# A change to a kernel

A Trainium2 kernel in Tile. Each change is traced through the code before it is run; then its result is given, and at the end why.

## The inputs

From the reference program:

~~~python
D_MODEL = 1024
BATCH = 1
SEQ = 512
DEPTH = 2
DEC_BATCH = 1
DEC_SEQ = 256
PAST_LEN = 128
GRID_W = 64
HEAD_DIM = 64
D_FF = 2752
NORM_EPS = 1e-6
ROPE_THETA = 10000.0
Q_BLOCK = 128
NA_HEADS = 8
NA_WIN_ROWS = 8
NA_WIN_COLS = 16
MLA_HEADS = 8
MLA_Q_RANK = 384
MLA_KV_RANK = 256
MLA_NOPE_DIM = 64
MLA_ROPE_DIM = 32
MLA_V_DIM = 64
GQA_HEADS = 16
GQA_KV_HEADS = 4
N_EVEN = (DEPTH + 1) // 2
N_ODD = DEPTH // 2
NA_WIDTH = NA_HEADS * HEAD_DIM
AB_IN_WIDTH = 3 * NA_WIDTH + MLA_Q_RANK + MLA_KV_RANK + MLA_ROPE_DIM
AB_OUT_WIDTH = NA_WIDTH + MLA_HEADS * MLA_V_DIM
C_OUT_WIDTH = GQA_HEADS * HEAD_DIM
C_IN_WIDTH = C_OUT_WIDTH + 2 * GQA_KV_HEADS * HEAD_DIM
kernel_name = "hybrid_grid_encoder_na_mla_gqa"
_drawn_inputs = setup_inputs
def setup_inputs(seed: int = 0) -> dict:
    key = jax.random.key(seed)
    ks = jax.random.split(key, 24)
    def dense(k, shape, fan_in):
        return jax.random.normal(k, shape, jnp.float32) * (fan_in ** -0.5)
    def gain(k, shape):
        return 1.0 + 0.02 * jax.random.normal(k, shape, jnp.float32)
    return {
        "x_prompt": jax.random.normal(ks[0], (BATCH, SEQ, D_MODEL), jnp.float32),
        "x_sample": jax.random.normal(ks[1], (DEC_BATCH, DEC_SEQ, D_MODEL), jnp.float32),
        "norm_ffn1": gain(ks[2], (DEPTH, D_MODEL)),
        "ffn1_wg": dense(ks[3], (DEPTH, D_MODEL, D_FF), D_MODEL),
        "ffn1_wu": dense(ks[4], (DEPTH, D_MODEL, D_FF), D_MODEL),
        "ffn1_wd": dense(ks[5], (DEPTH, D_FF, D_MODEL), D_FF),
        "norm_mix": gain(ks[6], (DEPTH, D_MODEL)),
        "ab_w_in": dense(ks[7], (N_EVEN, D_MODEL, AB_IN_WIDTH), D_MODEL),
        "ab_na_bias": 0.02 * jax.random.normal(ks[8], (N_EVEN, NA_HEADS, 2 * NA_WIN_ROWS - 1, 2 * NA_WIN_COLS - 1), jnp.float32),
        "ab_q_norm": gain(ks[9], (N_EVEN, MLA_Q_RANK)),
        "ab_w_uq": dense(ks[10], (N_EVEN, MLA_Q_RANK, MLA_HEADS * (MLA_NOPE_DIM + MLA_ROPE_DIM)), MLA_Q_RANK),
        "ab_kv_norm": gain(ks[11], (N_EVEN, MLA_KV_RANK)),
        "ab_w_ukv": dense(ks[12], (N_EVEN, MLA_KV_RANK, MLA_HEADS * (MLA_NOPE_DIM + MLA_V_DIM)), MLA_KV_RANK),
        "ab_w_out": dense(ks[13], (N_EVEN, AB_OUT_WIDTH, D_MODEL), AB_OUT_WIDTH),
        "c_w_in": dense(ks[14], (N_ODD, D_MODEL, C_IN_WIDTH), D_MODEL),
        "c_q_norm": gain(ks[15], (N_ODD, HEAD_DIM)),
        "c_k_norm": gain(ks[16], (N_ODD, HEAD_DIM)),
        "c_w_out": dense(ks[17], (N_ODD, C_OUT_WIDTH, D_MODEL), C_OUT_WIDTH),
        "norm_ffn2": gain(ks[18], (DEPTH, D_MODEL)),
        "ffn2_wg": dense(ks[19], (DEPTH, D_MODEL, D_FF), D_MODEL),
        "ffn2_wu": dense(ks[20], (DEPTH, D_MODEL, D_FF), D_MODEL),
        "ffn2_wd": dense(ks[21], (DEPTH, D_FF, D_MODEL), D_FF),
        "final_norm": gain(ks[22], (D_MODEL,)),
    }
def setup_inputs(seed=0):
    import zlib
    import numpy as np
    out = dict(_drawn_inputs(seed))
    spreads = {}
    factors = {'norm_ffn1': 4.479,
     'norm_mix': 8.0,
     'ab_na_bias': 8.0,
     'ab_q_norm': 8.0,
     'ab_kv_norm': 8.0,
     'c_q_norm': 8.0,
     'c_k_norm': 8.0,
     'norm_ffn2': 5.111,
     'final_norm': 2.825}
    for name, (base, spread) in spreads.items():
        noise = np.random.default_rng([zlib.crc32(name.encode()), seed]).standard_normal(out[name].shape)
        drawn = base * np.exp(spread * noise) if base else spread * noise
        out[name] = __import__('jax').numpy.asarray(drawn.astype(out[name].dtype))
    for name, factor in factors.items():
        out[name] = (out[name] * factor).astype(out[name].dtype)
    return out
~~~

## The kernel

This version passes the check below. Parts that the changes do not touch are left out, as marked.

~~~python
from collections import deque
from contextlib import ExitStack
import numpy as np
import concourse.bass as bass
import concourse.tile as tile
from concourse import mybir
from concourse.masks import make_identity
F32 = mybir.dt.float32
F32R = mybir.dt.float32r
AF = mybir.ActivationFunctionType
ALU = mybir.AluOpType
AX = mybir.AxisListType
E = mybir.EngineType
NOSYNC = mybir.DependencyInfo(mybir.DependencyClass.NoSync, mybir.DependencyReason.DATA)
P = 128
D = 1024
KT = D // P
DFF = 2752
NP_, NS = 512, 256
T = NP_ + NS
# ... lines 21 to 23 left out
HD = 64
NAH, MH, GH, GKV = 8, 8, 16, 4
QR, KVR, ROPE = 384, 256, 32
MD = HD + ROPE
BP, BS = 63, 127
TH = T // 2
HALVES = (slice(0, TH), slice(TH, T))
NEG = -1e30
def f32(ap):
    return ap.bitcast(F32)
# ... lines 34 to 47 left out
        self.k, self.pool, self.tag, self.bufs = k, pool, tag, bufs
        self.todo, self.raw, self.ready = deque(), deque(), deque()
# ... lines 50 to 52 left out
    def entry(self, load, prepare):
        self.todo.append((load, prepare))
    def fetch(self, n):
        while len(self.raw) < n and len(self.raw) < len(self.todo):
            self.raw.append(self.todo[len(self.raw)][0]())
# ... lines 58 to 61 left out
    def get(self, ahead=0):
        self.prefetch(1 + ahead)
        return self.ready.popleft()
# ... lines 65 to 88 left out
class Kernel:
    def __init__(self, tc, ctx, I):
        self.tc, self.nc, self.ctx, self.I = tc, tc.nc, ctx, I
        nc = self.nc
        self.const = ctx.enter_context(tc.tile_pool(name="const", bufs=1))
        self.dram = ctx.enter_context(tc.tile_pool(name="dram", bufs=1, space=bass.MemoryType.DRAM))
# ... lines 95 to 107 left out
        self.wp = ctx.enter_context(tc.tile_pool(name="w", bufs=3))
        self.gu = Weights(self, self.wp, "gu", 4)
# ... lines 110 to 112 left out
    def pool(self, name, bufs=1, side="left", **kw):
        return self.tc.tile_pool(name=name, bufs=bufs, side=side, reuse_waits="tile", **kw)
    def psum_pool(self, name, bufs=1):
        return self.tc.tile_pool(name=name, bufs=bufs, space=bass.MemoryType.PSUM, reuse_waits="tile")
    def other(self):
        return "left" if self.side == "right" else "right"
    def load_weight(self, parts, rows, n):
        raw = self.wp.tile([P, 1024], F32, tag="raw", name="raw")
        for view, src in parts(raw):
            self.nc.sync.dma_start(out=view, in_=src)
        return raw
    def split_weight(self, pool, tag, bufs, raw, rows, n):
        nc = self.nc
        hi = pool.tile([P, 1024], F32R, tag=tag + "h", name=tag + "h", bufs=bufs)
        lo = pool.tile([P, 1024], F32R, tag=tag + "l", name=tag + "l", bufs=bufs)
# ... lines 128 to 132 left out
        nc.scalar.copy(out=h, in_=r)
# ... lines 134 to 142 left out
    def open_next(self, kind, first=False):
        self.hpool = ExitStack()
        p = self.hpool.enter_context(self.pool("hp", side=self.side))
        if kind == "f":
            self.comb = {n: [p.tile([P, KT // 2, TH], F32R, name=f"{n}{q}") for q in "hl"] for n in ("b11", "b21")}
# ... lines 148 to 151 left out
    def open_x(self, first=False):
# ... lines 153 to 156 left out
        self.ss = p.tile([P, T], F32, name="ss")
# ... lines 158 to 160 left out
    def load_x(self, src, psum, stage, gain):
        nc = self.nc
        raws, g = [], None
# ... lines 164 to 171 left out
        for i, raw in enumerate(raws):
            c = slice(i * P, (i + 1) * P)
            for half in range(2):
                ps = psum.tile([P, 512], F32, tag="ps", name="ps")
# ... lines 176 to 186 left out
                self.norm_half(0, psum.tile([P, 512], F32, tag="ps", name="ps"), g)
# ... lines 188 to 193 left out
    def raw_stats(self, stage, raw, i):
        if i == 0:
            self.ms = self.const.tile([P, TT], F32, tag="ms", name="ms", bufs=2)
        sq = stage.tile([P, D], F32, name="xsq")
        self.nc.scalar.activation(out=sq, in_=raw, func=AF.Square, accum_out=self.ms[:, i:i + 1])
    def rstd(self, ms, a=0, b=TT, src=None):
        nc = self.nc
        nc.vector.tensor_scalar(out=ms[:, a:b], in0=ms[:, a:b] if src is None else src, scalar1=1.0 / D, scalar2=EPS, op0=ALU.mult, op1=ALU.add)
        nc.gpsimd.tensor_tensor(out=self.rc[:, a:b], in0=ms[:, a:b], in1=self.expo[:, a:b], op=ALU.pow)
    def spread(self, j, gain, q):
        nc = self.nc
        x, h, l = (t[:, j, HALVES[q]] for t in (self.x, self.h, self.l))
        nc.scalar.activation(out=h, in_=x, func=AF.Copy, scale=gain[:, j:j + 1])
        nc.vector.scalar_tensor_tensor(out=l, in0=x, scalar=gain[:, j:j + 1], in1=f32(h), op0=ALU.mult, op1=ALU.subtract)
        self.square(j, q)
    def square(self, j, q):
        nc = self.nc
        c = HALVES[q]
        if j == 0:
            nc.scalar.activation(out=self.ss[:, c], in_=self.x[:, j, c], func=AF.Square)
# ... lines 214 to 221 stand in the diff
        nc = self.nc
        rr = self.rstd_rows(q, ps)
        x = self.xn[q]
        for j in range(KT):
            nc.vector.scalar_tensor_tensor(out=x[:, j], in0=self.x[:, j, HALVES[q]], scalar=gain[:, j:j + 1], in1=rr,
                                           op0=ALU.mult, op1=ALU.mult)
            if j % 2:
                n, m = f"b{j // 4 + 1}{q + 1}", j % 4
                hi, lo = (t[:, m - 1:m + 1] for t in self.comb[n])
                nc.scalar.copy(out=hi, in_=x[:, j - 1:j + 1])
                nc.vector.tensor_tensor(out=lo, in0=x[:, j - 1:j + 1], in1=f32(hi), op=ALU.subtract)
    def combine(self, n, out, a, b):
        nc = self.nc
        nc.vector.tensor_tensor(out=out, in0=a, in1=b, op=ALU.subtract)
        hi, lo = self.comb[n]
        nc.scalar.copy(out=hi, in_=out)
        nc.vector.tensor_tensor(out=lo, in0=out, in1=f32(hi), op=ALU.subtract)
    def rstd_cols(self, ps, tiles=range(TT), exact=True):
# ... lines 240 to 242 left out
            sh = self.xp.tile([P, T], F32R, tag="sq", name="ssh", bufs=2)
            sl = self.xp.tile([P, T], F32R, tag="sq", name="ssl", bufs=2)
# ... lines 245 to 255 left out
    def rstd_rows(self, q, ps):
# ... lines 257 to 262 left out
        nc.vector.tensor_tensor(out=rl, in0=rc, in1=f32(rh), op=ALU.subtract)
        ident = self.ident.rearrange("p (o c) -> p o c", o=1).broadcast_to([P, n, P])
        for m, r in enumerate((rh, rl)):
            d = self.xp.tile([P, n, P], F32R, tag="sq", name="diag", bufs=2)
            nc.vector.tensor_tensor(out=d, in0=ident, in1=f32(r).rearrange("p (t o) -> p t o", o=1).broadcast_to([P, n, P]), op=ALU.mult)
            nc.tensor.matmul(ps[:, :TH], self.onesr, d.rearrange("p t c -> p (t c)"), start=m == 0, stop=m == 1)
        return ps[:, :TH]
    def gains(self, name, row):
        g = self.const.tile([P, KT], F32, name=f"g_{name}_{row}")
        with self.nc.allow_non_contiguous_dma(reason="a small vector onto partitions"):
            self.nc.sync.dma_start(out=g, in_=self.I[name][row].rearrange("(j p) -> p j", p=P))
        return g
    NS = 20
# ... lines 276 to 281 stand in the diff
        cols = lambda w, t: w.rearrange("(k p) f -> p k f", p=P)[:, :, t * P:(t + 1) * P]
        def both(raw, ws=(wg, wu)):
            r = raw.rearrange("p (k s c) -> p k s c", k=KT, s=2)
            return [(r[:, :, s, :], w.rearrange("(k p) f -> p k f", p=P)[:, :, nf * P:]) for s, w in enumerate(ws)]
        whole = lambda src: lambda raw: [(raw.rearrange("p (k c) -> p k c", k=KT), src)]
        for w in (wg, wu):
            self.gu.plan(whole(cols(w, self.NS)), P, 1024)
        self.gu.plan(both, P, 1024)
        for t in range(self.NS):
            self.plan_up(F, t, [whole(cols(w, t)) for w in (wg, wu)])
        F.tq = [self.dram.tile([7, P, 2, TH], F32, name=f"tq{n}_{q}") for q in range(self.NS // 4)]
        F.rest = [self.dram.tile([P, T], F32, name=f"rest{n}_{q}") for q in range(2)]
        F.wd = wd
        for i in self.DOWN:
            if i == 0:
                self.plan_rest(wd)
                continue
            for q in range(self.NS // 4):
# ... lines 300 to 329 stand in the diff
    def load_block(self, tile, F, q, a, b):
        for m, src in enumerate(self.down_block(F.wd, q, a, b)):
            self.nc.sync.dma_start(out=tile[:, 512 * m:512 * m + 512], in_=src)
        return tile
    def plan_down(self, F, i, q):
        nc = self.nc
        tt = nc.vector.tensor_tensor
        new = lambda: self.wp.tile([P, 1024], F32, tag="raw", name="raw")
        def stash(which, a, b):
            t = F.stash.tile([P, 1024], F32, name=f"{which}{q}")
# ... lines 340 to 356 stand in the diff
            def load():
                if q < 2:
                    stash("A", 1, 1)
# ... lines 360 to 374 stand in the diff
        self.gu.plan(lambda raw: [(raw[:64, :], wd[a + P:, :]), (raw[64:, :], wd[a + P:, :])], P, -64)
    def mm3h(self, out, wh, wl, xh, xl, start, stop, more=False):
        nc = self.nc
        pairs = [(wh, xh), (wh, xl)] + ([(wl, xh)] if wl is not None else [])
        for n, (w, x) in enumerate(pairs):
            mm = nc.tensor.matmul(out, w, x, start=start and n == 0, stop=stop and n == len(pairs) - 1, skip_group_check=more)
        self.last_mm = mm.ins
    def ffn(self, n, gain, kind, done, after, final, jobs):
# ... lines 383 to 388 stand in the diff
            with ExitStack() as cb:
                p = cb.enter_context(self.pool("combb", side=other))
                for m in ("b22", "t1", "t2", "t3"):
                    self.comb[m] = [p.tile([P, KT // 2, TH], F32R, name=f"{m}{q}") for q in "hl"]
                self.comb["b12"] = [p.tile([P, KT // 2, TH], F32R, tag=f"bt{q}", name=f"b12{q}") for q in "hl"]
                psp = cb.enter_context(self.psum_pool("fps", 8))
                self.ffn_up(F, p, psp, gain)
            self.hpool.close()
            if kind == "final":
                self.open_x()
                final = self.open_final(ctx, final)
            else:
                self.open_next(kind)
            self.ffn_down(F, ctx, done, after, final, jobs)
    def ffn_up(self, F, cpool, psp, gain):
        nc = self.nc
        x = self.xn
        psum = lambda: psp.tile([P, 512], F32, tag="ps", name="ps")
        comb = self.comb
        lo, hi = slice(0, KT // 2), slice(KT // 2, KT)
        us = [self.gu.get(2 - i) for i in range(3)]
        with ExitStack() as cx:
            ep = cx.enter_context(self.pool("rest", side=self.side))
            for q in range(2):
                half = lambda name: ep.tile([P, TH], F32, name=name)
                pss = []
                for i, (wh, wl) in enumerate(us):
                    ps = psum()
                    pss.append(ps)
                    for k in range(KT):
                        w = slice(k * P, (k + 1) * P)
                        bh, bl = (t[:, k % 4] for t in comb[f"b{k // 4 + 1}{q + 1}"])
# ... lines 421 to 426 left out
                nc.scalar.activation(out=g, in_=pss[0][:, :TH], func=AF.Silu)
                nc.vector.tensor_tensor(out=act, in0=pss[1][:, :TH], in1=g, op=ALU.mult)
                nc.sync.dma_start(out=F.rest[0][:, HALVES[q]], in_=act)
                g, act, u2 = half("rg2"), half("ract2"), half("ru2")
                nc.scalar.activation(out=g[:64], in_=pss[2][:64, :TH], func=AF.Silu)
                nc.vector.tensor_copy(out=u2[64:], in_=pss[2][64:, :TH])
                nc.scalar.copy(out=u2[:64], in_=u2[64:])
                nc.vector.tensor_tensor(out=act[:64], in0=g[:64], in1=u2[:64], op=ALU.mult)
                nc.sync.dma_start(out=F.rest[1][:64, HALVES[q]], in_=act[:64])
                if q == 0:
                    b = lambda i, j: x[j - 1][:, (lo, hi)[i - 1]]
# ... lines 438 to 440 left out
        comb["t4"] = [cpool.tile([P, KT // 2, TH], F32R, tag=f"bt{q}", name=f"t4{q}") for q in "hl"]
        self.combine("t4", x[0][:, hi], x[0][:, hi], x[1][:, hi])
        self.xpool.close()
# ... lines 444 to 497 stand in the diff
        tu = self.tu
        def load(src, n):
            t = ring.tile([P, T], F32, tag="traw", name="traw", bufs=2)
            if n == T:
                nc.sync.dma_start(out=t.rearrange("p (m c) -> p m c", m=2), in_=src)
            elif n > 0:
                nc.sync.dma_start(out=t[:, :n], in_=src)
            else:
                for a in (0, 64):
                    nc.sync.dma_start(out=t[a:a + 64, :-n], in_=src)
            return t
        def split(t, n):
            th = ring.tile([P, T], F32R, tag="th", name="th", bufs=2)
            tl = ring.tile([P, T], F32R, tag="tl", name="tl", bufs=2)
            nc.scalar.copy(out=th[:, :n], in_=t[:, :n])
            nc.vector.tensor_tensor(out=tl[:, :n], in0=t[:, :n], in1=f32(th[:, :n]), op=ALU.subtract)
            return th, tl
        rests = 0
        for i in self.DOWN + (0,):
            if i == 0:
# ... lines 518 to 520 left out
                tu.entry(lambda c=c: load(F.rest[1][:64, c], -TH), lambda t: split(t, TH))
            else:
                for q in range(self.NS // 4):
                    tu.entry(lambda i=i, q=q: load(F.tq[q][self.TROW[i]], T), lambda t: split(t, T))
    ADDS = {1: [(0, 0)], 4: [(1, 0)], 5: [(1, 1), (0, 1)], 2: [(0, 0)], 6: [(0, 1)], 7: [(1, 1), (1, 0)], 3: [(0, 1)]}
    def ffn_down(self, F, ctx, done, after, final, jobs):
        nc = self.nc
        gu, tu, x = self.gu, self.tu, self.x
        NQ = self.NS // 4
        F.stash = ctx.enter_context(self.pool("stash", side=self.other()))
        F.A, F.C = {}, {}
        misc = ctx.enter_context(self.pool("misc", side=self.other())).tile([P, T], F32, name="misc") if jobs else None
        psp = ctx.enter_context(self.psum_pool("dps", 2))
        new = lambda tag: psp.tile([P, 1024], F32, tag=tag, name=tag)
        for j in range(KT):
            nc.sync.dma_start(out=x[:, j], in_=self.xscr[j])
        def add(ps, js, c, w=TH, per=512):
            n = len(js)
            v = ps.rearrange("p (b c) -> p b c", c=per)[:, :n, :w]
            xs = x[:, js[0]:js[0] + n, c]
# ... lines 541 to 556 stand in the diff
            if q and final is not None:
                for i in range(TT // 2, TT):
                    ps = new("x")
                    c = slice(i * P - TH, i * P - TH + P)
                    for j in range(KT):
                        w, o = slice(j * P, (j + 1) * P), ps[:, j * P:(j + 1) * P]
                        self.mm3h(o, wh[:, w], wl[:, w], ah[:, c], al[:, c], True, False)
                        self.mm3h(o, sh[:, w], None, bh[:, c], bl[:, c], False, True)
                    add(ps, range(KT), slice(i * P, (i + 1) * P), P, P)
                    final(i, new("y"))
                return
            for j0 in range(0, KT, 2):
                ps = new("x")
                for j in (j0, j0 + 1):
                    w, o = slice(j * P, (j + 1) * P), ps[:, (j - j0) * 512:(j - j0) * 512 + TH]
                    self.mm3h(o, wh[:, w], wl[:, w], ah[:, :TH], al[:, :TH], True, False)
                    self.mm3h(o, sh[:, w], None, bh[:, :TH], bl[:, :TH], False, True)
                add(ps, (j0, j0 + 1), HALVES[q])
                if done is not None:
# ... lines 576 to 581 stand in the diff
                continue
            banks = chain if i in (1, 6, 7) else [new("y" if i == 3 else "x") for _ in range(2)]
            for q in product(i, banks, i not in (6, 7)):
                if i == 3:
                    if final is not None and q > 0 and q < 4:
# ... lines 587 to 594 stand in the diff
        p = ctx.enter_context(self.pool("fin", side=self.side))
        gb = p.tile([P, D], F32, name="gb")
        nc.sync.dma_start(out=gb, in_=self.I["final_norm"].rearrange("(o d) -> o d", o=1).broadcast_to([P, D]))
        ms = p.tile([P, TT], F32, name="fms")
        def leave(i, ps):
            for j in range(KT):
                nc.tensor.transpose(ps[:, j * P:(j + 1) * P], self.x[:, j, i * P:(i + 1) * P], self.ident)
            y = p.tile([P, D], F32, tag="y", name="y", bufs=3)
            sq = p.tile([P, D], F32, tag="ysq", name="ysq", bufs=2)
            nc.scalar.activation(out=sq, in_=ps, func=AF.Square, accum_out=ms[:, i:i + 1])
            self.rstd(ms, i, i + 1)
            nc.vector.tensor_tensor(out=y, in0=ps, in1=gb, op=ALU.mult)
            for c in (slice(0, 512), slice(512, 1024)):
# ... lines 608 to 622 left out
    def proj(self, i, us, n, out, k0=0, k1=KT):
        nc = self.nc
        s = slice(i * P, (i + 1) * P)
        for k in range(k0, k1):
            wh, wl = us[k // 4]
# ... lines 628 to 636 left out
        return self.pj.tile([P, 512], F32, tag=self.tq_tag, name="tq", bufs=1)
# ... lines 638 to 664 left out
    def proj_chunks(self, groups, age, first=False):
        for group in groups:
            us = {}
            for pair in range(3):
                for c, (n, post, key) in enumerate(group):
# ... lines 670 to 686 left out
                    if first:
                        first = False
# ... lines 689 to 698 left out
    def attention(self, heads, fill, rate, poll, lead=6, pbufs=9, late=False, start_fill=1400):
        nc = self.nc
        pool = self.ap_
        of = pool.tile([P, T], F32, name="of")
        S = [(i, n) for i, h in enumerate(heads) for n in range(h.ns)]
        TS = [(i, n) for i, h in enumerate(heads) for n in range(h.ns)]
        st, uses, outs = {}, {}, {}
        self.sums = sums = {}
# ... lines 707 to 731 left out
        def s_step():
# ... lines 733 to 746 left out
            src = ps
            if bias is not None:
                for a, b, bt in bias:
                    nc.vector.tensor_tensor(out=pt[:, a:b], in0=ps[:, a:b], in1=bt, op=ALU.add)
                src = pt
# ... lines 752 to 808 left out
        def leave(h, o, moves):
            k, half = divmod(h.slot, 2)
            mine, its = slice(half * HD, half * HD + HD), slice((1 - half) * HD, (1 - half) * HD + HD)
            if not late and k not in sums:
                sums[k] = pool.tile([P, T], F32, tag="osum", name="osum", bufs=2)
# ... lines 814 to 843 left out
    def bias_tables(self, n, misc):
# ... lines 845 to 847 left out
        raw = misc[:rows * NAH, :cells]
        for r in range(rows):
            d = nc.sync.dma_start(out=raw[r * NAH:(r + 1) * NAH],
                                  in_=self.I["ab_na_bias"][0][:, 7 - r:7 - r + rows].rearrange("h a c -> h (a c)"))
            self.after_product(d)
# ... lines 853 to 858 stand in the diff
            nc.scalar.copy(out=tv[:, pad + a:pad + a + m], in_=rv[:, a:a + m])
            d = self.dram.tile([rows, NAH, ln, w * rows], F32, name=f"nbd_{name}{w}")
            nc.sync.dma_start(out=d.rearrange("r h l x -> (r h) l x"),
                              in_=t[:, o:o + w * rows].rearrange("q (o x) -> q o x", o=1).broadcast_to([rows * NAH, ln, w * rows]))
            self.nb.append(d)
    def rope_tables(self, misc):
# ... lines 865 to 867 left out
        tab, out = (self.xp.tile([P, T], F32, tag="sq", name="tab", bufs=2).rearrange("p (t s d) -> p t s d", t=TT, s=2)
                    for _ in range(2))
        g = misc[:, :2 * HD].rearrange("p (m d) -> p m d", m=2)
        gs = misc[:, 2 * HD:6 * HD].rearrange("p (m s d) -> p m s d", m=2, s=2)
# ... lines 872 to 877 stand in the diff
        nc.vector.tensor_copy(out=gs[:, :, 1, H2:], in_=g[:, :, :H2])
        for m, o in enumerate((out, tab)):
            nc.gpsimd.tensor_tensor(out=o, in0=tab, in1=gs[:, m].rearrange("p (o s) d -> p o s d", o=1)
                                    .broadcast_to([P, TT, 2, HD]), op=ALU.mult)
# ... lines 882 to 884 left out
    def load_bias(self, head):
# ... lines 886 to 892 left out
        for out, src in ((b[:, 0], win(p, PR, BP, 16, 31 - 8, 16, 256)),
# ... lines 894 to 913 left out
    def post_qk(self, u):
        nc = self.nc
        def post(pair, v):
# ... lines 917 to 919 left out
            for t in range(2):
                i = 2 * pair + t
                hl = self.npr.tile([P, 4, 4, HD], F32R, tag="hl", name="hl", bufs=2)
# ... lines 923 to 958 left out
    def latent_chunks(self, M):
        nc = self.nc
        for c in range(2):
            us = [self.gu.get() for _ in range(3)]
            for i in range(TT):
# ... lines 964 to 966 left out
                first = c == 0 and i < 2
# ... lines 968 to 1011 left out
    def split_v(self, hi, lo, i, v):
        nc = self.nc
        src = v.rearrange("p (a d) -> p a d", d=HD)
# ... lines 1015 to 1078 left out
            self.rstd_cols(p.tile([P, 512], F32, name="st"))
        self.xpool.close()
    def out_operand(self, fill, order, bufs, bounce=True):
        nc = self.nc
        self.ot = ExitStack()
        S = Obj()
        S.pool, S.done, S.todo, S.split, S.late, S.polls = None, set(), list(order), deque(), deque(), 0
# ... lines 1086 to 1097 left out
        def split(tail=False):
            _, k, t = S.split.popleft()
            eng = nc.vector if tail else nc.gpsimd
            s, r = t[:, 0], t[:, 1]
            eng.tensor_tensor(out=s, in0=s, in1=r, op=ALU.add)
            if S.pool is not None:
                nc.scalar.copy(out=self.o[:, k, 1], in_=s)
                eng.tensor_tensor(out=self.o[:, k, 0], in0=s, in1=f32(self.o[:, k, 1]), op=ALU.subtract)
                return
            nc.scalar.copy(out=r.bitcast(F32R), in_=s)
            eng.tensor_tensor(out=s.bitcast(F32R), in0=s, in1=r, op=ALU.subtract)
            nc.sync.dma_start(out=self.oscr[k], in_=t)
            S.late.append(k)
# ... lines 1111 to 1147 left out
        self.lq, self.clock, self.flip, self.held, self.spare_banks = deque(), 0, 0, 0, False
# ... lines 1149 to 1203 left out
    def open_mla(self, M, ctx, side):
# ... lines 1205 to 1207 left out
        NQ, NKV = QR // P, KVR // P
# ... lines 1209 to 1219 left out
        def prep(i):
            c = self.cat[:, i]
            cn = mp.tile([P, QR + KVR], F32, tag="cn", name="cn", bufs=1)
            s = mp.tile([P, 4], F32, tag="cs", name="cs", bufs=3)
            nc.scalar.activation(out=cn[:, :QR], in_=c[:, :QR], func=AF.Square, accum_out=s[:, 0:1])
            nc.scalar.activation(out=cn[:, QR:], in_=c[:, QR:QR + KVR], func=AF.Square, accum_out=s[:, 1:2])
            nc.vector.tensor_scalar(out=s[:, 0:1], in0=s[:, 0:1], scalar1=1.0 / QR, scalar2=EPS, op0=ALU.mult, op1=ALU.add)
            nc.vector.tensor_scalar(out=s[:, 1:2], in0=s[:, 1:2], scalar1=1.0 / KVR, scalar2=EPS, op0=ALU.mult, op1=ALU.add)
            nc.gpsimd.tensor_tensor(out=s[:, 2:4], in0=s[:, 0:2], in1=self.expo[:, 0:2], op=ALU.pow)
            nc.gpsimd.tensor_scalar(out=s[:, 2:3], in0=s[:, 2:3], scalar1=float(MD ** -0.5), scalar2=1.0, op0=ALU.mult, op1=ALU.mult)
            for m, (a, b) in enumerate(((0, QR), (QR, QR + KVR))):
                nc.vector.scalar_tensor_tensor(out=c[:, a:b], in0=c[:, a:b], scalar=s[:, 2 + m:3 + m], in1=gb[:, a:b],
                                               op0=ALU.mult, op1=ALU.mult)
            x = c[:, QR + KVR:]
            r = mp.tile([P, 2, ROPE], F32, tag="krt", name="krt", bufs=2)
            self.rotate(r[:, 0], r[:, 1], x, rope[:, i, 0], rope[:, i, 1], H2)
            nc.vector.tensor_tensor(out=r[:, 0], in0=r[:, 0], in1=r[:, 1], op=ALU.add)
            nc.vector.tensor_copy(out=kr[:, i, 0], in_=r[:, 0])
            nc.vector.tensor_tensor(out=kr[:, i, 1], in0=r[:, 0], in1=f32(kr[:, i, 0]), op=ALU.subtract)
            def transposes():
                tok = slice(i * P, (i + 1) * P)
                for a, b in ((0, NQ), (NQ, NQ + NKV)):
                    ps = gps.tile([P, 512], F32, tag="gt", name="gc", bufs=2)
                    for m in range(a, b):
                        nc.tensor.transpose(ps[:, (m - a) * P:(m - a + 1) * P], c[:, m * P:(m + 1) * P], self.ident)
                    pv = ps.rearrange("p (m t) -> p m t", t=P)[:, :b - a]
                    nc.scalar.copy(out=cth[:, a:b, tok], in_=pv)
                    nc.vector.tensor_tensor(out=ctl[:, a:b, tok], in0=pv, in1=f32(cth[:, a:b, tok]), op=ALU.subtract)
                    yield 330
            self.later(transposes())
        M.prep = prep
# ... lines 1251 to 1266 left out
        def product(out, us, n, per, base, count, tok):
            for m in range(count):
                wh, wl = us[m // per]
                c = slice((m % per) * n, (m % per + 1) * n)
                for a, w, first, last in ((cth, wh, m == 0, False), (cth, wl, False, False), (ctl, wh, False, m == count - 1)):
                    mm = nc.tensor.matmul(out, a[:, base + m, tok], w[:, c], start=first, stop=last)
                yield 500
            M.end = mm.ins
# ... lines 1275 to 1346 left out
    def mixer_gqa(self):
# ... lines 1348 to 1350 left out
        self.lq, self.clock, self.flip, self.held, self.spare_banks = deque(), 0, 0, 0, True
        H2 = HD // 2
        order = list(range(KT))
        with ExitStack() as ps, ExitStack() as ctx:
            self.pj = ps.enter_context(self.psum_pool("pj"))
            S = Obj()
# ... lines 1357 to 1412 left out
                            hl = gp.tile([P, 4, 4, HD], F32R, tag="hl", name="hlk", bufs=2)
# ... lines 1414 to 1419 left out
                        hl = gp.tile([P, 2, 4, 2, HD], F32R, tag="hl", name="hlq", bufs=2)
# ... lines 1421 to 1469 left out
            def head(h):
                class Head:
                    need = ("q", h // 4)
                    slot, ns = h, 5
                    def load(self):
# ... lines 1475 to 1495 left out
    def out_proj(self, order):
# ... lines 1497 to 1499 left out
        with self.psum_pool("ops", 4) as psp:
            new = lambda: psp.tile([P, 1024], F32, tag="ps", name="ps")
# ... lines 1502 to 1509 left out
            def add(j, q, ps):
                c = HALVES[q]
                nc.vector.tensor_tensor(out=self.x[:, j, c], in0=ps, in1=self.x[:, j, c], op=ALU.add)
                self.done(j, q)
# ... lines 1514 to 1541 left out
def network(tc, I, O, stages):
    with ExitStack() as ctx:
        k = Kernel(tc, ctx, I)
        k.F = {}
# ... lines 1546 to 1565 left out
        def after_for(n):
            def f(step, psum):
                if step == 0:
                    k.rstd_cols(psum(), range(TT // 2), exact=False)
                elif step == 1:
                    k.norm_half(0, psum(), gain[n])
            return f if stages[n][0] == "f" else None
        def view(dram, n, t):
# ... lines 1574 to 1576 left out
        def final(i):
            return view(O["y_prompt"], NP_, i) if i < NP_ // P else view(O["y_sample"], NS, i - NP_ // P)
        def first(i):
            return view(I["x_prompt"], NP_, i) if i < NP_ // P else view(I["x_sample"], NS, i - NP_ // P)
        with k.psum_pool("lps", 4) as psp, k.pool("load", side=k.other()) as stage:
            g = lambda kind, name, l: k.gains("norm_" + name if kind == "f" else "norm_mix", l)
# ... lines 1583 to 1589 stand in the diff
        if any(s[0] == "c" for s in stages):
            jobs += [k.rope_tables]
        k.has_rc = True
        for n, (kind, name, l) in enumerate(stages):
            last = n + 1 == len(stages)
            k.done = None if last else done_for(n + 1)
            k.after = None if last else after_for(n + 1)
            if kind == "f":
                k.ffn(n, gain[n], "final" if last else stages[n + 1][0], k.done, k.after, final if last else None, jobs)
                jobs = []
            elif kind == "ab":
# ... lines 1601 to 1615 left out
    arrays, I, O = {}, {}, {}
# ... lines 1617 to 1620 left out
        I[name] = nc.dram_tensor(f"in_{name}_dram", a.shape, mybir.dt.from_np(a.dtype), kind="ExternalInput").ap()
# ... lines 1622 to 1627 left out
~~~

## The check

Each version is built for the chip and then run in the instruction-level simulator with its race detector on. The run must end, and the outputs must be finite and agree with the reference within bounds. A version can fail by a data race, a semaphore race, a deadlock, NaN or inf, wrong values, a read of memory that it has not written, or a refusal by the build. The simulator fills memory that was never written with NaN and refuses most reads of bytes that still belong to an earlier tile. Tile gives a tile its slot at its first write; tiles of one tag take their slots in the order in which the code first writes them, while other ready work may be reordered; a deadlock over slots is found when the kernel is built.

## Change 1, to the kernel above

~~~diff
--- before.py
+++ after.py
@@ -214,8 +214,7 @@
         else:
             sq = self.xp.tile([P, T], F32, tag="sq", name="sq", bufs=2)
             nc.scalar.activation(out=sq[:, c], in_=self.x[:, j, c], func=AF.Square)
-            eng = nc.vector if j == KT - 1 else nc.gpsimd
-            eng.tensor_tensor(out=self.ss[:, c], in0=self.ss[:, c], in1=sq[:, c], op=ALU.add)
+            nc.vector.tensor_tensor(out=self.ss[:, c], in0=self.ss[:, c], in1=sq[:, c], op=ALU.add)
     def spill(self, j, q):
         self.nc.sync.dma_start(out=self.xscr[j][:, HALVES[q]], in_=self.x[:, j, HALVES[q]])
     def norm_half(self, q, ps, gain):
@@ -276,6 +275,12 @@
     OPS = {1: "b11", 2: "b21", 3: "b22", 4: "t4", 5: "t1", 6: "t2", 7: "t3"}
     def split(self, raw, n=1024):
         return self.split_weight(self.wp, "gu", 4, raw, P, n)
+    def split_high(self, raw, pool=None, tag="gu", bufs=4, n=1024):
+        hi, lo = ((pool or self.wp).tile([P, n], F32R, tag=tag + q, name=tag + q, bufs=bufs) for q in "hl")
+        self.nc.scalar.copy(out=hi, in_=raw)
+        return hi, lo
+    def split_low(self, raw, u):
+        self.nc.vector.tensor_tensor(out=u[1], in0=raw, in1=f32(u[0]), op=ALU.subtract)
     def plan_ffn(self, n, wg, wu, wd):
         nf = DFF // P
         F = self.F[n] = Obj()
@@ -300,30 +305,15 @@
                 self.plan_down(F, i, q)
         self.plan_rest(wd)
     def plan_up(self, F, t, views):
-        nc = self.nc
-        st = []
-        def sums():
-            g, u = st
-            H = 512
-            tt = nc.vector.tensor_tensor
-            tt(out=u[:, H:], in0=u[:, :H], in1=u[:, H:], op=ALU.add)
-            tt(out=u[:, :H], in0=g[:, :H], in1=u[:, :H], op=ALU.subtract)
-            tt(out=g[:, :H], in0=u[:, H:], in1=g[:, :H], op=ALU.subtract)
-            tt(out=g[:, H:], in0=g[:, H:], in1=g[:, :H], op=ALU.subtract)
-            return self.split(g)
         def load():
             g = self.load_weight(views[0], P, 1024)
             if t == 0:
-                st.extend((g, self.load_weight(views[1], P, 1024)))
-                return
+                return g, self.load_weight(views[1], P, 1024)
             u = F.evac.tile([P, 1024], F32, tag="rawu", name="rawu", bufs=2)
             for view, src in views[1](u):
-                nc.sync.dma_start(out=view, in_=src)
-            st.extend((g, u))
-        self.gu.entry(load, lambda _: self.split(st[0]))
-        self.gu.entry(lambda: None, lambda _: self.split(st[1][:, 512:], 512))
-        self.gu.entry(lambda: None, lambda _: sums())
-        self.gu.entry(lambda: None, lambda _: self.split(st[1]))
+                self.nc.sync.dma_start(out=view, in_=src)
+            return g, u
+        self.gu.entry(load, lambda raw: raw)
     DOWN = (1, 4, 5, 2, 6, 7, 0, 3)
     def down_block(self, wd, q, a, b):
         return [wd[(4 * q + 2 * m + b - 1) * P:(4 * q + 2 * m + b) * P, 512 * (a - 1):512 * a] for m in range(2)]
@@ -340,17 +330,20 @@
             getattr(F, which)[q] = self.load_block(t, F, q, a, b)
             return t
         def s1(raw):
-            A, C = F.A[q], F.C[q]
-            tt(out=C, in0=raw, in1=C, op=ALU.add)
-            u = self.split(C)
-            tt(out=C, in0=C, in1=A, op=ALU.subtract)
-            tt(out=A, in0=A, in1=raw, op=ALU.subtract)
-            return u
+            tt(out=F.C[q], in0=raw, in1=F.C[q], op=ALU.add)
+            return self.split(F.C[q])
+        def s2(_):
+            tt(out=F.C[q], in0=F.C[q], in1=F.A[q], op=ALU.subtract)
+            return self.split(F.C[q])
+        def s3(raw):
+            tt(out=raw, in0=F.A[q], in1=raw, op=ALU.subtract)
+            return self.split(raw)
         def s4(raw):
             tt(out=raw, in0=raw, in1=F.C[q], op=ALU.subtract)
             return self.split(raw)
+        block = lambda a, b: lambda: self.load_block(new(), F, q, a, b)
         if i == 1 and q < 2:
-            self.gu.entry(lambda: self.load_block(new(), F, q, 1, 1), self.split)
+            self.gu.entry(block(1, 1), self.split)
         elif i == 1:
             self.gu.entry(lambda: stash("A", 1, 1), self.split)
         elif i == 4:
@@ -360,15 +353,15 @@
                 return stash("C", 2, 2)
             self.gu.entry(load, self.split)
         elif i == 5:
-            self.gu.entry(lambda: self.load_block(new(), F, q, 2, 1), s1)
+            self.gu.entry(block(2, 1), s1)
         elif i == 2:
-            self.gu.entry(lambda: self.load_block(new(), F, q, 1, 2), self.split)
+            self.gu.entry(block(1, 2), self.split)
         elif i == 6:
-            self.gu.entry(lambda: F.C[q], self.split)
+            self.gu.entry(lambda: None, s2)
         elif i == 7:
-            self.gu.entry(lambda: F.A[q], self.split)
+            self.gu.entry(block(2, 1), s3)
         else:
-            self.gu.entry(lambda: self.load_block(new(), F, q, 1, 2), s4)
+            self.gu.entry(block(1, 2), s4)
     def plan_rest(self, wd):
         a = self.NS * P
         self.gu.plan(lambda raw: [(raw, wd[a:a + P, :])], P, 1024)
@@ -383,6 +376,7 @@
         F = self.F[n]
         other = self.other()
         with ExitStack() as ctx:
+            ctx.enter_context(self.tc.manual_schedule(engines={E.PE, E.DVE, E.Activation}))
             ring = ctx.enter_context(self.pool("ring", side=other))
             self.tu = Weights(self, ring, "t", 2)
             self.plan_acts(F, ring)
@@ -444,54 +438,119 @@
         with ExitStack() as cx:
             ep = F.evac = cx.enter_context(self.pool("evac", side=self.side))
             tt = nc.vector.tensor_tensor
-            prev = None
-            for t in range(self.NS):
-                def product(i, unit, o, ps, first=True):
-                    wh, wl = unit
-                    bh, bl = comb[self.OPS[i]]
-                    for k in range(KT // 2):
-                        w = slice(o + k * P, o + (k + 1) * P)
-                        self.mm3h(ps[:, :TH], wh[:, w], wl[:, w], bh[:, k], bl[:, k], first and k == 0, k == KT // 2 - 1, not first)
-                def copy(ps, name):
-                    c = ep.tile([P, TH], F32, tag=name, name=name, bufs=2)
-                    nc.scalar.copy(out=c, in_=ps[:, :TH])
-                    return c
+            H = 512
+            raws = {}
+            U = {}
+            def prep(t, n):
+                if t >= self.NS:
+                    return
+                if n == 0:
+                    raws[t] = self.gu.get()
+                    self.gu.fetch(1)
+                g, u = raws[t]
+                sub = lambda out, a, b: tt(out=out, in0=a, in1=b, op=ALU.subtract)
+                if n == 0:
+                    U[t, "a"] = self.split_high(g)
+                elif n == 1:
+                    self.split_low(g, U[t, "a"])
+                elif n == 2:
+                    U[t, "d"] = self.split_high(u[:, H:], ep, "gd", 2, H) if t else self.split_high(u[:, H:], n=H)
+                elif n == 3:
+                    self.split_low(u[:, H:], U[t, "d"])
+                elif n == 4:
+                    tt(out=u[:, H:], in0=u[:, :H], in1=u[:, H:], op=ALU.add)
+                elif n == 5:
+                    sub(u[:, :H], g[:, :H], u[:, :H])
+                elif n == 6:
+                    sub(g[:, :H], u[:, H:], g[:, :H])
+                elif n == 7:
+                    sub(g[:, H:], g[:, H:], g[:, :H])
+                elif n == 8:
+                    U[t, "c"] = self.split_high(g)
+                elif n == 9:
+                    self.split_low(g, U[t, "c"])
+                elif n == 10:
+                    U[t, "b"] = self.split_high(u)
+                elif n == 11:
+                    self.split_low(u, U[t, "b"])
+            def product(i, unit, o, ps, first=True):
+                wh, wl = unit
+                bh, bl = comb[self.OPS[i]]
+                for k in range(KT // 2):
+                    w = slice(o + k * P, o + (k + 1) * P)
+                    self.mm3h(ps[:, :TH], wh[:, w], wl[:, w], bh[:, k], bl[:, k], first and k == 0, k == KT // 2 - 1, not first)
+            def copy(ps, name):
+                c = ep.tile([P, TH], F32, tag=name, name=name, bufs=2)
+                nc.scalar.copy(out=c, in_=ps[:, :TH])
+                return c
+            acts = {}
+            def act_up(t, y, g):
+                acts[t] = act = ep.tile([P, 2, TH], F32, tag="act", name="act", bufs=3)
+                tt(out=act[:, 0], in0=y[:, :TH], in1=g[:, :TH], op=ALU.mult)
+            def act_gate(t, c22, g):
+                tt(out=acts[t][:, 1], in0=c22, in1=g[:, TH:], op=ALU.mult)
+                if t % 2 == 0:
+                    nc.sync.dma_start(out=F.tq[t // 4][0][:, t // 2 % 2], in_=acts[t][:, 0])
+                else:
+                    nc.sync.dma_start(out=F.tq[t // 4][1:3, :, t // 2 % 2].rearrange("i p c -> p i c"), in_=acts[t])
+            def sums(t, n):
+                if t < 1 or t % 2 == 0:
+                    return
+                b1, b2 = acts[t - 1], acts[t]
+                if n == 0:
+                    acts["s"] = ep.tile([P, 4, TH], F32, tag="tl", name="tl", bufs=2)
+                tl = acts["s"]
+                a, b = ((b1[:, 1], b1[:, 0]), (b2[:, 1], tl[:, 0]), (b2[:, 1], b1[:, 1]), (b2[:, 0], tl[:, 1]))[n]
+                tt(out=tl[:, n], in0=a, in1=b, op=ALU.subtract)
+                if n == 3:
+                    nc.sync.dma_start(out=F.tq[t // 4][3:7, :, t // 2 % 2].rearrange("i p c -> p i c"), in_=tl)
+            for n in range(9):
+                prep(0, n)
+            last = None
+            for t in range(self.NS + 1):
+                if t == self.NS:
+                    act_up(t - 1, *last[:2])
+                    act_gate(t - 1, *last[1:][::-1])
+                    for n in range(4):
+                        sums(t - 1, n)
+                    break
                 y, b, c = psum(), psum(), psum()
                 g = ep.tile([P, T], F32, tag="g", name="g", bufs=2)
-                act = ep.tile([P, 2, TH], F32, tag="act", name="act", bufs=3)
-                ua = self.gu.get(2)
-                product(1, ua, 0, y)
+                if last:
+                    act_up(t - 1, *last[:2])
+                    act_gate(t - 1, *last[1:][::-1])
+                prep(t, 9)
+                prep(t, 10)
+                product(1, U[t, "a"], 0, y)
                 a1 = copy(y, "a1")
-                ud = self.gu.get(2)
-                product(2, ua, 512, b)
+                prep(t, 11)
+                sums(t - 1, 0)
+                product(2, U[t, "a"], H, b)
                 tt(out=g[:, :TH], in0=b[:, :TH], in1=a1, op=ALU.add)
-                uc = self.gu.get(2)
-                product(6, uc, 0, y, False)
+                prep(t + 1, 0)
+                prep(t + 1, 1)
+                prep(t + 1, 2)
+                sums(t - 1, 1)
+                product(6, U[t, "c"], 0, y, False)
                 u2 = copy(y, "u2")
-                ub = self.gu.get(2)
-                product(5, ub, 512, c)
+                prep(t + 1, 3)
+                prep(t + 1, 4)
+                sums(t - 1, 2)
+                product(5, U[t, "b"], H, c)
                 p5 = copy(c, "p5")
-                product(7, ub, 0, y, False)
+                prep(t + 1, 5)
+                prep(t + 1, 6)
+                sums(t - 1, 3)
+                product(7, U[t, "b"], 0, y, False)
                 c22 = ep.tile([P, TH], F32, tag="c22", name="c22", bufs=2)
                 tt(out=c22, in0=y[:, :TH], in1=p5, op=ALU.add)
-                product(3, uc, 512, c, False)
+                prep(t + 1, 7)
+                product(3, U[t, "c"], H, c, False)
+                prep(t + 1, 8)
                 tt(out=g[:, TH:], in0=c[:, :TH], in1=u2, op=ALU.add)
                 nc.scalar.activation(out=g, in_=g, func=AF.Silu)
-                product(4, ud, 0, y, False)
-                tt(out=act[:, 0], in0=y[:, :TH], in1=g[:, :TH], op=ALU.mult)
-                tt(out=act[:, 1], in0=c22, in1=g[:, TH:], op=ALU.mult)
-                q, m = t // 4, t // 2 % 2
-                if t % 2 == 0:
-                    nc.sync.dma_start(out=F.tq[q][0][:, m], in_=act[:, 0])
-                    prev = act
-                    continue
-                tl = ep.tile([P, 4, TH], F32, tag="tl", name="tl", bufs=2)
-                tt(out=tl[:, 0], in0=prev[:, 1], in1=prev[:, 0], op=ALU.subtract)
-                tt(out=tl[:, 1], in0=act[:, 1], in1=tl[:, 0], op=ALU.subtract)
-                tt(out=tl[:, 2], in0=act[:, 1], in1=prev[:, 1], op=ALU.subtract)
-                tt(out=tl[:, 3], in0=act[:, 0], in1=tl[:, 1], op=ALU.subtract)
-                nc.sync.dma_start(out=F.tq[q][1:3, :, m].rearrange("i p c -> p i c"), in_=act)
-                nc.sync.dma_start(out=F.tq[q][3:7, :, m].rearrange("i p c -> p i c"), in_=tl)
+                product(4, U[t, "d"], 0, y, False)
+                last = y, g, c22
     TROW = {1: 0, 2: 1, 3: 2, 5: 3, 6: 4, 7: 5, 4: 6}
     def plan_acts(self, F, ring):
         nc = self.nc
@@ -541,16 +600,16 @@
             nc.vector.scalar_tensor_tensor(out=xs, in0=v, scalar=0.5, in1=xs, op0=ALU.mult, op1=ALU.add)
         def product(i, banks, first):
             for q in range(NQ):
-                (wh, wl), (th, tl) = gu.get(2), tu.get(1)
+                (th, tl), (wh, wl) = tu.get(1), gu.get(2)
                 for j in range(4):
                     out = banks[j // 2][:, j % 2 * 512:j % 2 * 512 + TH]
                     for m in range(2):
                         w, c = slice(512 * m + P * j, 512 * m + P * j + P), slice(TH * m, TH * m + TH)
                         self.mm3h(out, wh[:, w], wl[:, w], th[:, c], tl[:, c], first and q + m == 0, q + m == NQ, not first)
+                    if q + 1 == NQ and j % 2:
+                        for r, c in self.ADDS[i]:
+                            add(banks[j // 2], [4 * r + j - 1, 4 * r + j], HALVES[c])
                 yield q
-            for b, ps in enumerate(banks):
-                for r, c in self.ADDS[i]:
-                    add(ps, [4 * r + 2 * b, 4 * r + 2 * b + 1], HALVES[c])
         def rest(q):
             (wh, wl), (sh, _) = gu.get(1), gu.get(1)
             (ah, al), (bh, bl) = tu.get(1), tu.get(1)
@@ -576,6 +635,7 @@
                     done(j0, q)
                     done(j0 + 1, q)
         chain = [new("y") for _ in range(2)]
+        running = None
         for i in self.DOWN:
             if i == 0:
                 rest(0)
@@ -587,8 +647,12 @@
                         final(q - 1, new("x"))
                     elif after is not None:
                         after(q, lambda: new("x"))
-                elif jobs and q == 4:
-                    jobs.pop(0)(misc)
+                elif jobs and q % 2 == 0:
+                    if running is None:
+                        running = jobs[0](misc)
+                    if next(running, True):
+                        running = None
+                        jobs.pop(0)
         rest(1)
     def open_final(self, ctx, out):
         nc = self.nc
@@ -853,6 +917,7 @@
         rv = raw.rearrange("q (a c) -> q c a", a=rows)
         t = self.xp.tile([P, T], F32, tag="sq", name="nb", bufs=2)[:rows * NAH]
         self.after_product(nc.gpsimd.memset(t[:, :width * rows], NEG))
+        yield
         for w, ln, o in ((width, lanes, 0), (31, 8, width * rows)):
             a, m, pad = (0, 31, 0) if o else (7, 16, (w - 31) // 2)
             tv = t[:, o:o + w * rows].rearrange("q (c k) -> q c k", k=rows)
@@ -872,6 +937,7 @@
         self.after_product(nc.sync.dma_start(out=tab, in_=self.I["rope_c"]))
         for m, name in enumerate(("c_q_norm", "c_k_norm")):
             self.after_product(nc.sync.dma_start(out=g[:, m], in_=self.I[name].broadcast_to([P, HD])))
+        yield
         nc.vector.tensor_scalar(out=g[:, 0], in0=g[:, 0], scalar1=0.125, scalar2=None, op0=ALU.mult)
         nc.vector.tensor_copy(out=gs[:, :, 0], in_=g)
         nc.vector.tensor_copy(out=gs[:, :, 1, :H2], in_=g[:, :, H2:])
@@ -1583,7 +1649,7 @@
             with tc.manual_schedule(engines={E.PE, E.DVE, E.Activation}):
                 gain = [k.load_x(first, psp, stage, lambda: g(*stages[0]))]
             gain += [g(*s) for s in stages[1:]]
-            k.gu.fetch(3)
+            k.gu.fetch(2)
         k.nb, jobs = [], []
         if any(s[0] == "ab" for s in stages):
             jobs += [lambda m: k.bias_tables(0, m), lambda m: k.bias_tables(1, m)]
~~~

### Trace

1. Hunks, in order.
- `square`: the sum into `self.ss` is always on DVE.
- New `split_high`/`split_low`: tags `guh`/`gul`, or `gdh`/`gdl`, with hi and lo written separately.
- `plan_up`: one entry per t, returning (g, u).
- `plan_down`: s1, s2, s3 spread over i = 5, 6, 7, with block (2,1) loaded again for i = 7.
- `ffn`: `manual_schedule` for PE, DVE and Activation around both `ffn_up` and `ffn_down`.
- `ffn_up`: software-pipelined; `gd` (2 bufs) joins `evac`; activations of t are written in iteration t+1.
- `ffn_down`: `tu.get` before `gu.get`; adds per bank inside the last q; jobs become generators run at even q.
- `bias_tables`, `rope_tables`: a `yield` each. `gu.fetch(3)` becomes `fetch(2)`.

2. `square`: both operands are SBUF, legal on DVE. This closes at once.

3. Does the transform keep its arithmetic? n=0,1 split the raw g, and n=2,3 split `u[:, H:]`, before n=4 overwrites it. n=4..7 repeat the four old `tt` lines in order. n=8,9 split g as "c" and n=10,11 split u as "b". Products 1,2 take a; 6,3 take c; 5,7 take b; 4 takes d at offset 0 of a 512-wide tile. These match the removed `ua, ud, uc, ub`.

4. Slots in `ffn_up` under a fixed order. `raw` has 3: g0, u0, g1, then g2. g2 is fetched inside `prep(1,0)` of iteration 0, and g0's last read is `prep(0,9)`, earlier. g3 takes u0's slot in iteration 1, and u0 ended at `prep(0,11)`. `rawu` has 2: u3 is fetched at `prep(2,0)` in iteration 1, after `prep(1,11)`, the last read of u1. None blocks.

5. `guh` has 4: a0, d0, c0, b0, a1, c1. a1 is written at `prep(1,0)`, after product 2, the last user of a0. Could c1, at `prep(1,8)`, need d0's slot, which product 4 reads later? c0 and b0 have been used up by then, and even if ACT waited for d0, product 4 needs only the DVE read for `c22` and splits already issued. PE therefore advances and ACT resumes. From t=1 on, d lives in `gd`: d(t+2) is written in iteration t+1, after product 4 of t.

6. `gul` low parts are first written in the order a, d, c, b, the order of creation. PSUM `ps` has 8 and an iteration uses 3; y(t) is last read at the start of t+1. `g` and `c22` (2 bufs) are read at the start of t+1, before their successors are written. `act` (3): act(t-2) is last read in iteration t, while act(t+1), its slot successor, is first written in t+2. These close.

7. `sums`: for t-1=1 the pairs are (b1[1],b1[0]), (b2[1],tl0), (b2[1],b1[1]), (b2[0],tl1), the removed formulas. At t=20, `act_up`, `act_gate` and four `sums(19, n)` run before `break`. `last[1:][::-1]` is (c22, g), as `act_gate` expects.

8. At t=19 `fetch(1)` loads the first down entry; q=0 uses `raw`, so no stash is needed. Entry t=1 needs `F.evac`, set before `prep(0,0)`. Whether the omitted body of `prefetch` loads further ahead is not printed.

9. Space: `evac` grows by 2×2×2048 = 8192 bytes. Parts visible then: w 45056, b11/b21 24576, combb 61440, ring 18432, evac 56320, in all 205824 of about 208 KiB. The constants are partly left out, so the total cannot be formed; about 7 KiB remains for them.

10. Down transforms: C = raw + C at i=5; C −= A at i=6; raw = A − raw at i=7; raw − C at i=3. A now stays intact until i=7. The values equal the old ones.

11. Jobs: each takes two `next` calls, so three jobs take 6 of 18 even-q visits in i = 1,4,5,2,6,7. `next` returns None at the yield and True at the end, which pops the job. All finish before i=3.

12. Slots in `ffn_down`, now in fixed order. In `product`, `tu.get(1)` holds q and q+1, with q−1 used up: 2 tiles of `th` and `tl`, 2 bufs. `gu.get(2)` holds 3 of 4. This fits.

13. `rest(0)` comes after i=7. The last `tu.get(1)` of i=7 leaves the rest[0] operand "a" ready. In `(ah, al), (bh, bl) = tu.get(1), tu.get(1)`, the first call prepares "b" and pops a. The second finds only b ready, so `prefetch(2)` prepares the next entry, "c" = the q=0 operand of i=3. `split` asks for `th`, `tl` with `bufs=2`, while a and b hold both slots. The gu reads precede and need no more.

14. Does the wait for that slot resolve, as in step 5? DVE reaches `nc.vector.tensor_tensor(out=tl[:, :n]...)` for c before any instruction of the j0 loop, and it must wait until a's last reader. That reader is the `self.mm3h(... ah, al ...)` of j0=6, j=7.

15. Can PE get there? Each j0 takes `ps = new("x")`, with 2 slots of two banks. j0=0 and j0=2 take both. j0=4 writes a third tile, which needs the first released by `add(ps, (j0, j0 + 1), HALVES[q])`, a `nc.vector.scalar_tensor_tensor`. That add stands behind the split of c in DVE's fixed order. DVE waits for PE's j0=6; PE at j0=4 waits for DVE. The cycle is closed. ACT is likewise held at `th` of c.

16. What avoided it earlier? `ffn_down` had no manual schedule, so ready adds could pass the blocked split. The new `ctx.enter_context(self.tc.manual_schedule(...))` encloses `ffn_down` and removes that freedom. Only an unseen cap inside `prefetch` could avoid the third operand; `get` asks for `1 + ahead` ready.

17. Forecast: arithmetic and `ffn_up` ordering hold, and space is tight but not shown to overflow. The fault met first is the slot cycle in `rest(0)`, certain under the fixed DVE order if `prefetch(2)` fills to two. The build should find it as a deadlock.

Verdict before the run: it deadlocks (chance of passing: 17 in 100).

### Result

The version deadlocked.

~~~text
DeadlockException: Deadlock detected!
Tile th_4418 (needed by I-4420, InstTensorCopy from kernel.py::571) is waiting for a slot of tag 'th' (without tag= or offset=, a tile's tag is its name) of pool 'ring' (bufs=2); all of that tag's slots are held by th_4362, th_4412.
Tile traw_4564 (needed by I-4565, InstDMACopy from kernel.py::561) is waiting for a slot of tag 'traw' (without tag= or offset=, a tile's tag is its name) of pool 'ring' (bufs=2); all of that tag's slots are held by traw_4416, traw_4518.
Tile raw_4608 (needed by I-4609, InstDMACopy from kernel.py::322) is waiting for a slot of tag 'raw' (without tag= or offset=, a tile's tag is its name) of pool 'w' (bufs=3); all of that tag's slots are held by raw_4524, raw_4532, raw_4570.
Tile x_4468 (needed by I-4469, InstMatmult from kernel.py::373) is waiting for a slot of tag 'x' (without tag= or offset=, a tile's tag is its name) of pool 'dps' (bufs=2); all of that tag's slots are held by x_4422, x_4444.
If the tiles on a line above must be live at the same time, raise bufs= for their tag or give some of them another tag.
  line 1690, in kernel: with tile.TileContext(nc, schedule_with_timeline_sim=True) as tc:
~~~

## Trying a fix

Step 15 found this cycle. `th_4362` and `th_4412` are the two operands of `rest(0)`, `th_4418` is the third asked for by the second `tu.get(1)`, and `x_4422`, `x_4444`, `x_4468` are its first three `x` tiles. The `raw` and `traw` lines name later loads queued behind it.

~~~diff
--- before.py
+++ after.py
@@ -613,5 +613,5 @@
         def rest(q):
             (wh, wl), (sh, _) = gu.get(1), gu.get(1)
-            (ah, al), (bh, bl) = tu.get(1), tu.get(1)
+            (ah, al), (bh, bl) = tu.get(1), tu.get()
             if q and final is not None:
                 for i in range(TT // 2, TT):
~~~

The first call still readies both operands and the second only pops one, so `rest` needs two of two slots. The `th`, `tl` splits for i = 3 then stand behind every add of `rest(0)` in DVE order, and wait only for products already issued. The gu side holds at most the last unit of i = 7, two rest units and one more, four of four. A later deadlock, hidden so far, remains the main risk. Chance of passing: 75 in 100.

The patched version passed the check.

The run confirms that the version passes with one changed argument, and no hidden second fault shows; the patched version was not run on a chip. The patch cures the fault for the check and keeps the manual schedule. It gives up preparing the first i=3 operand during `rest(0)`. The forecast's counts follow the printed `get` but rest on the left-out `prefetch`. No other printed place needs mending.

## Why change 1 failed

Under a fixed order, a split that waits for a slot holds back all later work on its engine, the `add` calls that release PSUM included. A look-ahead may therefore ask for no slot whose release depends on that later work. The rule comes from the code, the settled behavior of slots and the message. Before the change, the same `tu.get` line stood in a `ffn_down` without a manual schedule, where ready adds could overtake the blocked split.

On a chip. The build stops while the instructions are being ordered, so no program exists and nothing reaches a chip.

The trace in hindsight. The cause is the real one, and steps 13 to 16 decided it.

Step 13 has one false clause: "The gu reads precede and need no more". By the same prefetch rule the second `gu.get(1)` finds only sh ready and prepares i=3's q=0 pair. With wh and sh that makes three of four slots, or four while the last q of i=7 is unreleased, so it still fits.

The counts in steps 9 and 11 hold: 205824 bytes, and 6 of 18 visits. Steps 8 and 13 rested on the left-out `prefetch`; the message settles the doubt about its cap that steps 16 and 17 state. The patched version passed with the order of `prep` in `ffn_up` untouched, which bears out step 5's finding that this order does not deadlock, and it also settles that the space suffices.

To carry over. When a manual schedule is extended over code that prefetches operands, count the live tiles at each `get` with its look-ahead. Then check that no blocked split stands, on the same engine, ahead of work that the slot's release needs, directly or through another engine.
